# A change to a kernel

A Trainium2 kernel in Tile for eight cores. Each change is traced through the code before it is run; then its result is given, and at the end why.

## The inputs

From the reference program:

~~~python
D_MODEL = 1024
BATCH = 1
SEQ = 512
DEPTH = 2
N_HEADS_A = 8
D_COMP_A = 32
D_V_A = 2 * D_COMP_A
WIDTH_A = N_HEADS_A * D_V_A
ROPE_DIMS = D_COMP_A // 4
ROPE_THETA = 500000.0
Q_BLOCK = 128
WIDTH_B = 512
CONV_WIDTH = 31
N_GROUPS_C = 4
GROUP_C = 128
WIDTH_C = N_GROUPS_C * GROUP_C
N_BRANCH = 3
IN_WIDTH = 3 * WIDTH_A + 2 * WIDTH_B + WIDTH_C
D_FF = -(-8 * D_MODEL // (3 * 256)) * 256
EPS = 1e-6
kernel_name = 'hybrid_diffattn_conformer_fnet_gated'
_drawn_inputs = setup_float32
def setup_float32(seed: int = 0) -> dict:
    key = jax.random.key(0)
    ks = jax.random.split(key, 24)
    f32 = jnp.float32
    L, D = DEPTH, D_MODEL
    def nrm(k, shape, scale):
        return jax.random.normal(k, shape, f32) * scale
    return {
        'x': nrm(ks[0], (BATCH, SEQ, D), 1.0),
        'norm1_g': 1.0 + nrm(ks[1], (L, D), 0.02),
        'w_in': nrm(ks[2], (L, D, IN_WIDTH), D ** -0.5),
        'qnorm_g': 1.0 + nrm(ks[3], (L, D_COMP_A), 0.02),
        'knorm_g': 1.0 + nrm(ks[4], (L, D_COMP_A), 0.02),
        'lambda_q1': nrm(ks[5], (L, D_COMP_A), 0.1),
        'lambda_k1': nrm(ks[6], (L, D_COMP_A), 0.1),
        'lambda_q2': nrm(ks[7], (L, D_COMP_A), 0.1),
        'lambda_k2': nrm(ks[8], (L, D_COMP_A), 0.1),
        'subln_g': 1.0 + nrm(ks[9], (L, D_V_A), 0.02),
        'w_proj_a': nrm(ks[10], (L, WIDTH_A, D), WIDTH_A ** -0.5),
        'conv_w': nrm(ks[11], (L, CONV_WIDTH, WIDTH_B), CONV_WIDTH ** -0.5),
        'conv_b': nrm(ks[12], (L, WIDTH_B), 0.02),
        'conv_ln_g': 1.0 + nrm(ks[13], (L, WIDTH_B), 0.02),
        'conv_ln_b': nrm(ks[14], (L, WIDTH_B), 0.02),
        'w_proj_b': nrm(ks[15], (L, WIDTH_B, D), WIDTH_B ** -0.5),
        'w_proj_c': nrm(ks[16], (L, WIDTH_C, D), WIDTH_C ** -0.5),
        'w_gate': nrm(ks[17], (L, D, N_BRANCH * D), D ** -0.5),
        'b_gate': nrm(ks[18], (L, N_BRANCH * D), 0.02),
        'w_out': nrm(ks[19], (L, D, D), D ** -0.5),
        'norm2_g': 1.0 + nrm(ks[20], (L, D), 0.02),
        'w_ffn_in': nrm(ks[21], (L, D, 2 * D_FF), D ** -0.5),
        'w_ffn_out': nrm(ks[22], (L, D_FF, D), D_FF ** -0.5),
    }
def setup_float32(seed=0):
    import zlib
    import numpy as np
    out = dict(_drawn_inputs(seed))
    spreads = {}
    factors = {'qnorm_g': 4.694,
     'knorm_g': 6.361,
     'lambda_k2': 3.086,
     'subln_g': 4.676,
     'conv_b': 3.154,
     'conv_ln_g': 5.307,
     'conv_ln_b': 5.81,
     'b_gate': 8.0,
     'norm2_g': 3.223}
    for name, (base, spread) in spreads.items():
        noise = np.random.default_rng([zlib.crc32(name.encode()), seed]).standard_normal(out[name].shape)
        drawn = base * np.exp(spread * noise) if base else spread * noise
        out[name] = __import__('jax').numpy.asarray(drawn.astype(out[name].dtype))
    for name, factor in factors.items():
        out[name] = (out[name] * factor).astype(out[name].dtype)
    return out
def setup_inputs():
    return {k: jnp.asarray(v).astype(jnp.bfloat16) for k, v in setup_float32(0).items()}
~~~

## The kernel

This version passes the check below. Parts that the changes do not touch are left out, as marked.

~~~python
import math
import numpy as np
import ml_dtypes
import concourse.bass as bass
from concourse import mybir
AF = mybir.ActivationFunctionType
ALU = mybir.AluOpType
AX = mybir.AxisListType
BF = mybir.dt.bfloat16
F32 = mybir.dt.float32
I32 = mybir.dt.int32
EPS = 1e-6
# ... lines 13 to 15 left out
T = S // NC_
# ... lines 17 to 43 left out
def kernel(tc, ins, outs):
# ... lines 45 to 52 left out
    V, A, PE, GP = nc.vector, nc.scalar, nc.tensor, nc.gpsimd
    with tc.sbuf_pool(name="w", bufs=1) as wp, tc.sbuf_pool(name="wk", bufs=2) as wk, tc.sbuf_pool(name="w1", bufs=1) as w1, \
# ... lines 55 to 75 left out
        with tc.collective(replica_groups=G8, shared_outs=[t[:] for t in {id(t): t for t in rb.values()}.values()], sems=NSEM) as cc:
# ... lines 77 to 94 left out
            def load_win(l):
                w = W[l]["win"] = wp.tile([128, 8, 448], BF, name=f"win{l}", tag="win")
                wv = ins["w_in"][l].rearrange("(k p) f -> p k f", p=128)
                for i in range(5):
                    ld(out=w[:, :, 64 * i:64 * i + 64], in_=wv[:, :, bass.ds(pid * 64 + 512 * i, 64)])
                    if i == 1 and l == 0:
                        ld(out=xts[1][:], in_=xv[:, NB:2 * NB, :])
                        ld(out=cwt[:], in_=ins["conv_w"].rearrange("l t c -> (l t) c")[:, own64])
                        ld(out=rowq[:, 0:64], in_=ins["qnorm_g"].rearrange("l e -> (l e)").unsqueeze(0))
                        ld(out=rowq[:, 64:128], in_=ins["knorm_g"].rearrange("l e -> (l e)").unsqueeze(0))
# ... lines 105 to 160 left out
            ld(out=row[:, 0:128], in_=ins["subln_g"].rearrange("l e -> (l e)").unsqueeze(0))
            for i, n in enumerate(["lambda_q1", "lambda_k1", "lambda_q2", "lambda_k2"]):
                ld(out=row[:, 128 + 64 * i:192 + 64 * i], in_=ins[n].rearrange("l e -> (l e)").unsqueeze(0))
# ... lines 164 to 174 left out
            def run(g, n=10 ** 6):
                for _ in range(n):
                    if next(g, None) is None:
                        break
            def later(n, g):
                for _ in range(n):
                    yield 1
                yield from g
            def steps(g, n):
                for _ in range(n):
                    if next(g, None) is None:
                        return
                    yield 1
# ... lines 188 to 190 left out
            def par(*gens):
                gens = list(gens)
                while gens:
                    gens = [g for g in gens if next(g, None) is not None]
# ... lines 195 to 212 left out
            def spread(ps, h, b, P):
                for i in range(2):
                    PE.matmul(ps, h[:, i, b:b + 1].to_broadcast([128, P]), ident, start=(i == 0), stop=(i == 1))
            def bcast(h, n, dst):
                ps = sm_t([128, n * 128])
                for b in range(n):
                    spread(ps[:, b * 128:(b + 1) * 128], h, b, 128)
                A.activation(dst, ps[:], AF.Copy)
            warm = wk.tile([128, 1], F32, name="warm")
            V.memset(warm[:], 0.0)
            A.activation(warm[:], warm[:], AF.Exp)
            wz = wp.tile([128, 512], BF, name="wz")
            V.memset(wz[:], 0.0)
            def busy(ps, n):
                N = ps.shape[-1]
                for _ in range(n):
                    PE.matmul(ps, wz[:, 0:128], wz[:, 0:N], start=True, stop=True)
            psd = mm_t([128, 512])
            busy(psd[:], 8)
            psg = sm_t([128, 8], BF)
            PE.transpose(psg[:], smg[:], ident[0:8, 0:8])
            g1 = wp.tile([128, 8], F32, name="g1")
            V.tensor_copy(g1[:], psg[:])
            vxp = wp.tile([128, 4], F32, name="vxp")
            vx = wp.tile([128, 4], F32, name="vx0")
            rs0 = wp.tile([128, 4], F32, name="rs0")
            rbc0 = wp.tile([128, 512], F32, name="rbc0")
            wq_hi = w1.tile([128, 8, 128], BF, name="wq_hi")
            wq_lo = w1.tile([128, 8, 128], BF, name="wq_lo")
            w0 = W[0]["win"]
            def x_in(c):
                for h in range(2):
                    ps = at_t([128, 4, T], BF)
                    for k in range(4):
                        for b in range(NB):
                            PE.transpose(ps[:, k, b * 128:(b + 1) * 128], xts[c][:, b, (4 * h + k) * 128:(4 * h + k + 1) * 128], ident)
                    V.tensor_copy(rb["x3", c][:, 4 * h:4 * h + 4, :], ps[:])
            def x_g(c, ks):
                for k in ks:
                    if c or k > 5:
                        GP.tensor_scalar(rb["x2", 0, c][:, k, :], rb["x3", c][:, k, :], g1[:, k:k + 1], None, op0=ALU.mult)
                    else:
                        A.activation(rb["x2", 0, c][:, k, :], rb["x3", c][:, k, :], AF.Copy, scale=g1[:, k:k + 1])
            def x_stat(c, bs=range(NB)):
                for b in bs:
                    junk = wk.tile([128, 1024], BF, name="junk", tag="l1")
                    A.activation(junk[:], xts[c][:, b, :], AF.Square, accum_out=vxp[:, c * NB + b:c * NB + b + 1])
            def x_vx(c):
                V.tensor_scalar(vx[:, c * NB:(c + 1) * NB], vxp[:, c * NB:(c + 1) * NB], 1.0 / 1024, EPS, op0=ALU.mult, op1=ALU.add)
            def w_hilo(k):
                A.activation(wq_hi[:, k, :], w0[:, k, 0:128], AF.Copy, scale=g1[:, k:k + 1])
                if k in (3, 6):
                    wg_ = wk.tile([128, 128], F32, name="wg_")
                    GP.tensor_scalar(wg_[:], w0[:, k, 0:128], g1[:, k:k + 1], None, op0=ALU.mult)
                    GP.tensor_tensor(wq_lo[:, k, :], wg_[:], wq_hi[:, k, :], op=ALU.subtract)
                    return
                V.scalar_tensor_tensor(wq_lo[:, k, :], w0[:, k, 0:128], g1[:, k:k + 1], wq_hi[:, k, :], op0=ALU.mult, op1=ALU.subtract)
            gqk = wp.tile([128, 2, 4, 32], F32, name="gqk")
            def gqk_in():
# ... lines 272 to 279 stand in the diff
            sgt = wp.tile([128, 2, 64], F32, name="sgt")
            dgw = []
            def small_params():
                psm = sm_t([128, 32], BF)
                PE.transpose(psm[:], sm[:], ident[0:32, 0:32])
                V.tensor_copy(smT[:], psm[:])
                V.tensor_scalar(smh[:], psm[:], 0.5, None, op0=ALU.mult)
                V.tensor_copy(smT[0:64, 17:23], smT[64:128, 17:23])
                V.tensor_copy(smh[0:64, 17:23], smh[64:128, 17:23])
            taps = wp.tile([128, 2, 16], BF, name="taps")
            GP.memset(taps[64:128, :, 15:16], 0.0)
            def tap_params():
                pt = sm_t([128, 2, 31])
                for h in range(2):
                    PE.matmul(pt[64 * h:64 * h + 64].rearrange("p l t -> p (l t)"), cwt[:], ident[0:62, 0:62], start=True, stop=True)
                V.tensor_scalar(taps[0:64], pt[0:64, :, 0:31:2], 0.5, None, op0=ALU.mult)
                V.tensor_scalar(taps[64:128, :, 0:15], pt[64:128, :, 1:31:2], 0.5, None, op0=ALU.mult)
            def tap_diag(l):
                d = wp.tile([128, 16, 64], BF, name=f"dgw{l}")
                GP.tensor_tensor(d[:], eye2.unsqueeze(1).to_broadcast([128, 16, 64]),
                                 taps[:, l, :].unsqueeze(2).to_broadcast([128, 16, 64]), op=ALU.mult)
                dgw.append(d)
            def lam_params():
                prow = mm_t([128, 384])
                PE.matmul(prow[:], ones[0:1, :], row[:], start=True, stop=True)
                rowb = wk.tile([128, 384], F32, name="rowb", tag="l1")
                A.activation(rowb[:], prow[:], AF.Copy)
                yield 1
                lamp = wk.tile([128, 2, 64], F32, name="lamp")
                rl = rowb[:, 128:384].rearrange("p (i t e) -> p i t e", i=2, t=2)
                V.tensor_tensor(lamp[:], rl[:, :, 0], rl[:, :, 1], op=ALU.mult)
                lams = wk.tile([128, 4], F32, name="lams")
                V.tensor_reduce(lams[:], lamp[:].rearrange("p i (l e) -> p (i l) e", l=2), axis=AX.X, op=ALU.add)
                yield 1
                lame = wk.tile([128, 4], F32, name="lame")
                A.activation(lame[:], lams[:], AF.Exp)
                V.tensor_tensor(nlam[:], lame[:, 2:4], lame[:, 0:2], op=ALU.subtract)
                for l in range(2):
                    li = 0.8 - 0.6 * math.exp(-0.3 * l)
                    V.tensor_scalar(nlam[:, l:l + 1], nlam[:, l:l + 1], -li, None, op0=ALU.add)
                    V.tensor_scalar(sgt[:, l, :], rowb[:, 64 * l:64 * l + 64], 1.0 - li, None, op0=ALU.mult)
            xo = [wk.tile([128, T], F32, name=f"xo0_{c}", tag=f"xr{c}") for c in range(NC_)]
            def x_own():
# ... lines 323 to 325 left out
                for c in range(NC_):
                    A.activation(xo[c][:], ps[:, c * T:(c + 1) * T], AF.Copy)
# ... lines 328 to 331 left out
            rbc = [rbc0[:, c * T:(c + 1) * T] for c in range(NC_)]
# ... lines 333 to 345 left out
            def qk_sq(P1):
                sq = wk.tile([128, NB, 128], F32, name="qk_sq")
                A.activation(sq[:], P1[:], AF.Square)
                return sq
            def qk_chain(l, c, P1, sq, qk3):
# ... lines 351 to 355 left out
                def rope():
                    V.tensor_tensor(ra[:], t1[:, :, :, 0:8], cw[:, :, 0].unsqueeze(2).to_broadcast([128, NB, 4, 8]), op=ALU.mult)
                    yield 1
                    V.tensor_tensor(rb_[:], t1[:, :, :, 0:8], cw[:, :, 1].unsqueeze(2).to_broadcast([128, NB, 4, 8]), op=ALU.mult)
# ... lines 360 to 364 left out
                V.tensor_tensor(t1[:], P1[:].rearrange("p b (g e) -> p b g e", g=4),
                                gqk[:, l].unsqueeze(1).to_broadcast([128, NB, 4, 32]), op=ALU.mult)
# ... lines 367 to 374 left out
                V.scalar_tensor_tensor(ms[:], vxc[c].unsqueeze(2).to_broadcast([128, NB, 4]), EPS, ms[:], op0=ALU.mult, op1=ALU.add)
# ... lines 376 to 382 left out
                V.tensor_tensor(qf[:], t1[:].rearrange("p b g e -> p (b g) e"), rq[:].unsqueeze(2).to_broadcast([128, NB * 4, 32]), op=ALU.mult)
                yield 1
                qfv = qf[:].rearrange("p (b g) e -> p b g e", g=4)
                A.activation(qk3[:, :, :, 0:32], qfv, AF.Copy)
                A.activation(qk3[:, :, 0:2, 64:96], qfv[:, :, 0:2], AF.Copy)
                A.activation(qk3[:, :, 2:4, 32:64], qfv[:, :, 2:4], AF.Copy)
# ... lines 389 to 394 left out
            def tk(c, qk3):
                for t_, dstT in ((1, kT), (0, qT)):
                    pk = at_t([128, 2, T], BF)
                    for j in range(2):
                        for b in range(NB):
                            PE.transpose(pk[0:96, j, b * 128:(b + 1) * 128], qk3[:, b, 2 * t_ + j, :], ident)
                    if t_:
                        V.tensor_copy(dstT[0:96, :, c * T:(c + 1) * T], pk[0:96])
                    else:
                        A.activation(dstT[0:96, :, c * T:(c + 1) * T], pk[0:96], AF.Copy)
            def v_in(l, c):
                w, X = W[l], xin[c]
                Pv = mm_t([128, NB, 64])
                for b in range(NB):
                    for k in range(8):
                        PE.matmul(Pv[:, b, :], X[:, k, b * 128:(b + 1) * 128], w["win"][:, k, 128:192], start=(k == 0), stop=(k == 7))
                return Pv
            def v_post(c, Pv):
                V.tensor_tensor(vt[:, c * NB:(c + 1) * NB, 0:64], Pv[:], rsc[c].unsqueeze(2).to_broadcast([128, NB, 64]), op=ALU.mult)
            def glu_pe(l, c):
                w, X = W[l], xin[c]
                P3 = mm_t([128, T])
                for k in range(8):
                    PE.matmul(P3[:], w["win"][:, k, 192:320], X[:, k, :], start=(k == 0), stop=(k == 7))
                return P3
            def glu_a(c, P3):
                sg = wk.tile([128, T], F32, name="glu_s")
                V.tensor_tensor(sg[:], P3[:], rbc[c], op=ALU.mult)
                th = wk.tile([64, T], F32, name="glu_t")
                A.activation(th[:], sg[64:128, :], AF.Tanh, scale=0.5)
                return sg, th
            def glu_b(c, sg, th):
                V.scalar_tensor_tensor(gpad[0:64, 15 + c * T:15 + (c + 1) * T], th[:], 1.0, sg[0:64, :], op0=ALU.add, op1=ALU.mult)
                A.activation(gpad[64:128, 14 + c * T:14 + (c + 1) * T], gpad[0:64, 15 + c * T:15 + (c + 1) * T], AF.Copy)
            def four_in(l, c):
                four_act(c, four_pe(l, c))
            def four_pe(l, c, P2=None, bs=range(NB)):
                w, X = W[l], xin[c]
                P2 = P2 or mm_t([128, NB, 128])
                for b in bs:
                    for k in range(8):
                        PE.matmul(P2[:, b, :], X[:, k, b * 128:(b + 1) * 128], w["win"][:, k, 320:448], start=(k == 0), stop=(k == 7))
                return P2
            def four_act(c, P2):
                rs, b0 = rsc[c], c * NB
                for b in range(NB):
# ... lines 441 to 447 stand in the diff
                    yield 1
                cv = w1.tile([128, T], F32, name="cv")
                cvb = w1.tile([128, T], BF, name="cvb")
                cq = w1.tile([128, T], BF, name="cq")
                cbias = smT[:, 17 + l:18 + l]
                A.activation(cvb[:], P4[:], AF.Identity, bias=cbias)
                A.activation(cq[:], P4[:], AF.Square, bias=cbias)
                A.activation(cv[:], P4[:], AF.Identity, bias=cbias)
                cvs.append((cv, cvb, cq))
            def conv_stat(l, cvb, cq):
                pst = sm_t([128, NB, 2, 2])
                for b in range(NB):
                    f = slice(b * 128, b * 128 + 128)
                    PE.matmul(pst[:, b, 0, :], cvb[:, f], hsel, start=True, stop=True)
                    PE.matmul(pst[:, b, 1, :], cq[:, f], hsel, start=True, stop=True)
                cst = wk.tile([128, 8], F32, name="cst")
                li_ = V.tensor_copy(cst[:].rearrange("p (c b t) -> p c b t", c=2, b=NB), pst[:].rearrange("p b t c -> p c b t"))
                xchg(rb["cs", l][:], cst[:], repeat="R p f -> S p R f")
                held[:] = [li_]
                load_wfi(l)
                load_wfo(l)
            def fourier(l):
                P5 = mm_t([128, 512])
                for b in range(4):
                    PE.matmul(P5[:], ft[:, b, :], tab[:, b, :], start=(b == 0), stop=(b == 3))
                yield 1
                fab = w1.tile([128, 512], BF, name="fab")
                A.activation(fab[:], P5[:], AF.Copy)
                yield 1
                P6 = mm_t([128, 256])
                PE.matmul(P6[:], CcT, fab[:, 0:256], start=True, stop=False)
                PE.matmul(P6[:], nScT, fab[:, 256:512], start=False, stop=True)
                frp = wk.tile([128, 256], BF, name="frp")
                A.activation(frp[:], P6[:], AF.Copy)
                xchg(rb["fr", l][:], frp[:], repeat="R p f -> S p R f")
            def ln_chain(l):
                red = wk.tile([128, 8], F32, name="ln_red")
                V.tensor_reduce(red[:], rb["cs", l][:].rearrange("p r f -> p f r"), axis=AX.X, op=ALU.add)
                yield 1
                V.tensor_scalar(red[:], red[:], 1.0 / 512, None, op0=ALU.mult)
                yield 1
                rv = red[:].rearrange("p (b t) -> p b t", t=2)
                lv = wk.tile([128, 4], F32, name="ln_v")
                lrm = wk.tile([128, 8], F32, name="ln_m")
                V.tensor_tensor(lv[:], rv[:, :, 0], rv[:, :, 0], op=ALU.mult)
                yield 1
                V.tensor_tensor(lv[:], rv[:, :, 1], lv[:], op=ALU.subtract)
                yield 1
                V.tensor_scalar(lv[:], lv[:], 0.0, EPS, op0=ALU.max, op1=ALU.add)
                yield 1
                yield from rsqrt(lv[:], lrm[:, 0:4], 4)
                V.tensor_tensor(lrm[:, 4:8], rv[:, :, 0], lrm[:, 0:4], op=ALU.mult)
                yield 1
                yield from hilo(lnh, lrm[:], 8, 1.0)
            def ln_apply(l, cv):
                ps = sm_t([128, 2, T])
                for i in range(2):
                    for b in range(4):
                        spread(ps[64 * (b // 2):64 * (b // 2) + 64, i, (b % 2) * 128:(b % 2) * 128 + 128], lnh, 4 * i + b, 64)
                yn = w1.tile([128, T], F32, name="yn")
                V.tensor_tensor(yn[:], cv[:], ps[:, 0, :], op=ALU.mult)
                yield 1
                V.tensor_tensor(yn[:], yn[:], ps[:, 1, :], op=ALU.subtract)
                yield 1
                V.tensor_scalar(yn[:], yn[:], smh[:, 19 + l:20 + l], smh[:, 21 + l:22 + l], op0=ALU.mult, op1=ALU.add)
                yt = w1.tile([128, T], F32, name="yt")
                A.activation(yt[:], yn[:], AF.Tanh)
                yield 1
                for c in range(NC_):
                    p = slice(64 * c, 64 * c + 64)
                    V.scalar_tensor_tensor(pay_ab[c][64:128, :], yt[p, :], 1.0, yn[p, :], op0=ALU.add, op1=ALU.mult)
                    yield 1
            def attn_s(c, b, mx, pool):
                for j in range(2):
                    pS = pool([128, 512])
                    PE.matmul(pS[:], qT[0:96, j, (c * NB + b) * 128:(c * NB + b + 1) * 128], kT[0:96, j, :], start=True, stop=True)
                    V.tensor_reduce(mx[:, j, b:b + 1], pS[:], axis=AX.X, op=ALU.max)
                    yield 1
            def attn_m(c, mx):
                V.tensor_scalar(mxt[c][:, :, 0], mx[:].rearrange("p j b -> p (j b)"), -1.0, None, op0=ALU.mult)
                pq = sm_t([128, 2, T], BF)
                for j in range(2):
                    for b in range(NB):
                        PE.transpose(pq[96:128, j, b * 128:(b + 1) * 128], mxt[c][:, j * NB + b, :], ident)
                return pq
            def attn_r(c, pq):
                V.tensor_copy(qT[96:97, :, c * T:(c + 1) * T], pq[96:97])
            def attn_e(c, j, nb=0):
                pe_ = wk.tile([128, 4, T], BF, name=f"pexp{j}")
                for kp in range(2):
                    pT = at_t([128, 2, T])
                    if kp == 0:
                        busy(pT[:].rearrange("p a f -> p (a f)"), nb)
                    for i in range(2):
                        kb = 2 * kp + i
                        PE.matmul(pT[:, i, :], kT[0:97, j, kb * 128:(kb + 1) * 128], qT[0:97, j, c * T:(c + 1) * T], start=True, stop=True)
                    A.activation(pe_[:, 2 * kp:2 * kp + 2, :], pT[:], AF.Exp, scale=32 ** -0.5)
                return pe_
# ... lines 546 to 549 left out
            def attn_n(l, c, po, ab_):
# ... lines 551 to 556 left out
                V.tensor_tensor(aa[:], po[:, :, :, 0:64], rsm[:].unsqueeze(3).to_broadcast([128, NB, 2, 64]), op=ALU.mult)
# ... lines 558 to 563 left out
                for b in range(NB):
                    A.activation(asq[:, b, :], a0[:, b, :], AF.Square, accum_out=am[:, b:b + 1])
                a1 = wk.tile([128, NB, 64], F32, name="a1")
                V.tensor_tensor(a1[:], a0[:], sgt[:, l].unsqueeze(1).to_broadcast([128, NB, 64]), op=ALU.mult)
# ... lines 568 to 572 left out
                V.tensor_tensor(ab_[:], a1[:], ar[:].unsqueeze(2).to_broadcast([128, NB, 64]), op=ALU.mult)
# ... lines 574 to 581 left out
            def gate_pe(l, c, br, nb=0, po=False):
                P7 = ppo.tile([128, T], F32, name="po", tag="po") if po else at_t([128, T])
                busy(P7[:], nb)
# ... lines 585 to 587 left out
            def gate_post(l, c, br, P7):
                gz = wk.tile([128, T], F32, name="gz")
                V.tensor_tensor(gz[:], P7[:], rbc[c], op=ALU.mult)
                A.activation(gts[c][:, br, :], gz[:], AF.Tanh, scale=0.5, bias=smh[:, 11 + 3 * l + br:12 + 3 * l + br])
# ... lines 592 to 623 left out
            def wout(l, c, P8):
                for R in range(8):
                    PE.matmul(P8[:], W[l]["wo"][:, R, :], rb["mg", l, c][:, R, :], start=(R == 0), stop=(R == 7))
                xo2 = wk.tile([128, T], F32, name=f"xo2_{l}{c}", tag=f"xr{c}")
                V.scalar_tensor_tensor(xo2[:], P8[:], 0.5, xown[c], op0=ALU.mult, op1=ALU.add)
                x2p = wk.tile([128, T], BF, name="x2p")
                A.activation(x2p[:], xo2[:], AF.Copy, scale=smT[:, 9 + l:10 + l])
                xchg(rb["x2", l, c][:], x2p[:], repeat="R p f -> S p R f")
                return xo2
            def stat_sq(x):
                xsq = wk.tile([128, T], BF, name="xsq")
                A.activation(xsq[:], x, AF.Square)
# ... lines 636 to 653 left out
            def rstd_b(h, name):
                o = wp.tile([128, T], F32, name=f"rb_{name}")
                bcast(h, NB, o[:])
                return o
            def ffn_in(l, c, i, nb=0):
# ... lines 659 to 661 left out
                busy(pg[:].rearrange("p a f -> p (a f)"), nb)
# ... lines 663 to 667 left out
            def ffn_act(i, mid, pg, r2h):
# ... lines 669 to 672 left out
                A.activation(zt[0:M], zh[0:M], AF.Tanh)
# ... lines 674 to 678 left out
            def ffn_out(l, c, mid, last=[]):
                w = W[l]["wfo"]
                ao = wk.tile([128, 8, T] if l == 0 else [128, NB, 8, 128], BF, name=f"ao{l}", tag="ao")
                for q in range(4):
# ... lines 683 to 697 left out
                    else:
                        A.activation(o, pf[:], AF.Copy)
# ... lines 700 to 702 left out
                        xchg(rb["a2", l, c][:, :, b * 128:(b + 1) * 128], ao[:, b], rearrange="R p S f -> S p R f")
                if l == 0:
                    xchg(rb["a2", l, c][:], ao[:], rearrange="R p S f -> S p R f")
            def ffn_sum(l, c):
                l3 = mm_t([128, T])
                for R in range(8):
                    PE.matmul(l3[:], ident, rb["a2", l, c][:, R, :], start=(R == 0), stop=(R == 7))
                return l3
            def next_x(c, l3, r2h, xo2):
                l4 = wk.tile([128, T], F32, name="l4")
                V.scalar_tensor_tensor(l4[:], l3[:], 2.0, r2h[:], op0=ALU.mult, op1=ALU.mult)
                x3 = wk.tile([128, T], F32, name=f"x3o_{c}", tag=f"xr{c}")
                V.tensor_tensor(x3[:], l4[:], xo2[:], op=ALU.add)
                x3p = wk.tile([128, T], BF, name="x3p")
                i = A.activation(x3p[:], x3[:], AF.Copy, scale=smT[:, 8:9])
                xchg(rb["x3", c][:], x3p[:], repeat="R p f -> S p R f")
                return x3
            def tok_b(xo2):
                xb = wk.tile([128, T], BF, name="xb")
                A.activation(xb[:], xo2[:], AF.Copy)
                return xb
            def tok_x(xb):
                px = ppo.tile([128, NC_, NB, 128], BF, name="po", tag="po")
                for c in range(NC_):
                    for b in range(NB):
                        PE.transpose(px[:, c, b, :], xb[c][:, b * 128:(b + 1) * 128], ident)
                xk = wk.tile([128, NC_, NB, 128], F32, name="xtk", tag="rbx")
                A.activation(xk[:], px[:], AF.Copy)
                return [xk[:, c] for c in range(NC_)]
            def final(c, b, r2, xk):
                l3 = (at_t if b else mm_t)([128, 128])
                for R in range(8):
                    PE.matmul(l3[:], ident, rb["a2", 1, c][:, R, b * 128:(b + 1) * 128], start=(R == 0), stop=(R == 7))
                fo = wk.tile([128, 128], BF, name="fo")
                V.scalar_tensor_tensor(fo[:], l3[:], r2[:, b:b + 1], xk[:, b, :], op0=ALU.mult, op1=ALU.add)
                rfo = rb["mg", 1, c][:].rearrange("p r f -> p (r f)").rearrange("p (b r f) -> p b r f", b=NB, r=8)[:, b]
                xchg(rfo, fo[:], repeat="R p f -> S p R f")
                t0 = c * T + b * 128
                outs_q.append((t0, rfo))
            def flush(after=None):
                for t0, rfo in outs_q:
                    d = nc.sync.dma_start(out=out[0, t0:t0 + 128, :], in_=rfo.rearrange("p r f -> p (r f)"))
                    held[:] = [after] if after is not None else []
                    hold(d)
# ... lines 747 to 809 stand in the diff
                for i in (1, 2):
                    gate_post(l, *gs[i], P7[i])
                ya, yb = proj(l, 0)
                m0 = gated_ab(0, ya, yb)
                if l == 0:
                    gate_post(l, *gs[3], P7[3])
                merge(l, 0, m0, proj_c(l, 0))
                if l == 0:
                    run(gz(l, 1, [gate_pe(l, 1, br) for br in (1, 2)], 1))
                ya, yb = proj(l, 1)
                m0 = gated_ab(1, ya, yb)
                merge(l, 1, m0, proj_c(l, 1))
            def layer_tiles():
                return (w1.tile([128, 4, 128], BF, name="ft"), [w1.tile([128, T], BF, name=f"pay_ab{c}") for c in range(NC_)],
                        [w1.tile([128, 3, T], F32, name=f"gts{c}") for c in range(NC_)])
            def second_half(l):
                vr = [vr_t(f"{l}2{c}") for c in range(2)]
                xo2, sq = [], []
                P8 = [mm_t([128, T]) for c in range(2)]
                busy(P8[0][:], 4)
                xo2.append(wout(l, 0, P8[0]))
                sq.append(stat_sq(xo2[0][:]))
                busy(P8[1][:], 8)
                stat(sq[0], rb["s2", l, 0])
                xo2.append(wout(l, 1, P8[1]))
                sq.append(stat_sq(xo2[1][:]))
                xb = [tok_b(xo2[c]) for c in range(2)] if l else None
                mids = [wk.tile([128, 3, T], BF, name=f"mid{c}") for c in range(2)]
                pg0 = ffn_in(l, 0, 0, 2)
                run(rstd(rb["s2", l, 0], vr[0][0], vr[0][1], vr[0][2], 0.5))
                stat(sq[1], rb["s2", l, 1], at_t)
                if l == 0:
                    load_win(1)
                    load_wg(1)
                r2h = [rstd_b(vr[0][2], f"{l}20")]
                xk = tok_x(xb) if l else None
                r1 = rstd(rb["s2", l, 1], vr[1][0], vr[1][1], vr[1][2], 0.5)
                pg1 = ffn_in(l, 0, 1)
                A0 = [ffn_act(i, mids[0], pg, r2h[0]) for i, pg in ((0, pg0), (1, pg1))]
                run(A0[0], 1)
                par(A0[0], steps(r1, 2))
                pg2 = ffn_in(l, 0, 2)
                A0.append(ffn_act(2, mids[0], pg2, r2h[0]))
                run(A0[1], 1)
                run(r1, 3)
                par(A0[1], r1)
                run(A0[2], 1)
                r2h.append(rstd_b(vr[1][2], f"{l}21"))
                run(A0[2])
                pg0 = ffn_in(l, 1, 0)
                a0 = ffn_act(0, mids[1], pg0, r2h[1])
                run(a0, 1)
                fo = ffn_out(l, 0, mids[0])
                run(fo, 2)
                run(a0)
                run(fo)
                pg1 = ffn_in(l, 1, 1)
                pg2 = ffn_in(l, 1, 2)
                A1 = [ffn_act(1, mids[1], pg1, r2h[1]), ffn_act(2, mids[1], pg2, r2h[1])]
                if l:
                    run(A1[0], 2)
                    run(A1[1], 1)
                    run(A1[0])
                    final(0, 0, vr[0][1], xk[0])
                    run(A1[1])
                    final(0, 1, vr[0][1], xk[0])
                else:
                    par(A1[0], later(1, A1[1]))
                l3 = ffn_sum(l, 0) if l == 0 else None
                return xo2, vr, r2h, mids, xk, l3
            ft, pay_ab, gts = layer_tiles()
            x_in(0)
            x_stat(0, [0])
            for k in range(8):
# ... lines 884 to 936 stand in the diff
            fo = ffn_out(0, 1, mids[1])
            run(fo, 2)
            stat(stat_sq(x3[0][:]), rb["s3", 0])
            run(fo)
            xq = xin = [rb["x3", c][:] for c in range(2)]
            ft, pay_ab, gts = layer_tiles()
            vr3 = [vr_t(f"3{c}") for c in range(2)]
            vxc, rsc, rbc = [v[0][:] for v in vr3], [v[1][:] for v in vr3], []
            P1 = [qk_in(1, 0)]
            sq = [qk_sq(P1[0])]
            q3 = [q3_t(0), q3_t(1)]
            gl0 = glu_pe(1, 0)
            Pv0 = v_in(1, 0)
            rc = rstd(rb["s3", 0], *vr3[0], 1.0)
            run(rc, 2)
            qc = qk_chain(1, 0, P1[0], sq[0], q3[0])
            par(rc, steps(qc, 9))
            l3 = ffn_sum(0, 1)
            x3.append(next_x(1, l3, r2h[1], xo2[1]))
            sq3 = stat_sq(x3[1][:])
            rbc.append(rstd_b(vr3[0][2], "30")[:])
            run(qc, 3)
            four_in(1, 0)
            stat(sq3, rb["s3", 1])
            load_proj(1)
            load_wo(1)
            run(qc)
            P70 = [gate_pe(1, 0, 0)]
            tk(0, q3[0])
            P1.append(qk_in(1, 1))
            sq.append(qk_sq(P1[1]))
            rc = rstd(rb["s3", 1], *vr3[1], 1.0)
            run(rc, 2)
            qc = qk_chain(1, 1, P1[1], sq[1], q3[1])
            run(qc, 1)
            g0 = glu_a(0, gl0)
            run(gz(1, 0, P70))
            v_post(0, Pv0)
            glu_b(0, *g0)
            gl1 = glu_pe(1, 1)
            Pv1 = v_in(1, 1)
            P70 = [gate_pe(1, 0, br) for br in (1, 2)]
            par(rc, qc)
            rbc.append(rstd_b(vr3[1][2], "31")[:])
            four_in(1, 1)
            for br in (1, 2):
                gate_post(1, 0, br, P70[br - 1])
            g1_ = glu_a(1, gl1)
            tk(1, q3[1])
            xown = [x3[0][:], x3[1][:]]
            def fill1():
                v_post(1, Pv1)
            mixers(1, lambda: glu_b(1, *g1_), fill1)
# ... lines 990 to 995 left out
~~~

## The check

Each version is built for the chip and then run in the instruction-level simulator with its race detector on. The run must end, and the outputs must be finite and agree with the reference within bounds. A version can fail by a data race, a semaphore race, a deadlock, NaN or inf, wrong values, a read of memory that it has not written, or a refusal by the build. The simulator fills memory that was never written with NaN and refuses most reads of bytes that still belong to an earlier tile. Tile gives a tile its slot at its first write; tiles of one tag take their slots in the order in which the code first writes them, while other ready work may be reordered; a deadlock over slots is found when the kernel is built.

## Change 1, to the kernel above

~~~diff
--- before.py
+++ after.py
@@ -272,8 +272,8 @@
                 prow = sm_t([128, 128])
                 PE.matmul(prow[:], ones[0:1, :], rowq[:], start=True, stop=True)
                 for l in range(2):
-                    V.tensor_copy(gqk[:, l].rearrange("p (a b) e -> p a b e", a=2),
-                                  prow[:].rearrange("p (a l e) -> p l a e", a=2, l=2)[:, l].unsqueeze(2).to_broadcast([128, 2, 2, 32]))
+                    A.activation(gqk[:, l].rearrange("p (a b) e -> p a b e", a=2),
+                                 prow[:].rearrange("p (a l e) -> p l a e", a=2, l=2)[:, l].unsqueeze(2).to_broadcast([128, 2, 2, 32]), AF.Copy)
             smT = wp.tile([128, 32], F32, name="smT")
             smh = wp.tile([128, 32], F32, name="smh")
             nlam = wp.tile([128, 2], F32, name="nlam")
@@ -441,7 +441,6 @@
                     A.activation(ft[:, b0 + b, :], P2[:, b, :], AF.Copy, scale=rs[:, b:b + 1])
             def conv(l, cvs):
                 P4 = mm_t([128, T])
-                busy(P4[:], 3)
                 for j in range(16):
                     for c in range(2):
                         PE.matmul(P4[64 * c:64 * c + 64, :], dgw[l][:, j, :], gpad[:, 2 * j + c * T:2 * j + (c + 1) * T], start=(j == 0), stop=(j == 15))
@@ -747,63 +746,64 @@
                 outs_q.clear()
             outs_q = []
             lnh = wp.tile([128, 2, 8], BF, name="lnh")
-            def mixers(l, gl1, fill):
+            def mixers(l, gl1, fill, fill2=None):
                 mx = [wk.tile([128, 2, NB], F32, name=f"mx{c}") for c in range(2)]
                 run(attn_s(0, 0, mx[0], at_t))
                 gl1()
                 run(attn_s(0, 1, mx[0], at_t))
+                cvs = []
+                cg = conv(l, cvs)
+                if fill is None:
+                    run(cg, 3)
+                pq = attn_m(0, mx[0])
+                attn_r(0, pq)
                 if fill:
                     fill()
-                cvs = []
-                cg = conv(l, cvs)
-                run(cg, 9)
-                pq = attn_m(0, mx[0])
-                attn_r(0, pq)
+                run(cg, 3)
                 run(attn_s(1, 0, mx[1], at_t))
+                run(cg, 3)
+                pe0 = attn_e(0, 0)
+                if fill2:
+                    fill2()
+                run(cg, 3)
                 run(attn_s(1, 1, mx[1], at_t))
+                run(cg, 3)
+                pe1 = attn_e(0, 1)
                 run(cg)
                 cv, cvb, cq = cvs[0]
-                conv_stat(l, cvb, cq)
-                pe0 = attn_e(0, 0)
-                pq = attn_m(1, mx[1])
-                ln = ln_chain(l)
-                attn_r(1, pq)
-                run(ln, 6)
-                pe1 = attn_e(0, 1)
-                if l == 0:
-                    P2 = four_pe(l, 1, None, [0])
                 po0 = ppo.tile([128, NB, 2, 72], F32, name="po", tag="po")
                 attn_pv(0, 0, pe0, po0)
+                pq = attn_m(1, mx[1])
+                attn_r(1, pq)
                 pe0 = attn_e(1, 0)
                 attn_pv(0, 1, pe1, po0)
-                if l == 0:
-                    four_pe(l, 1, P2, [1])
+                conv_stat(l, cvb, cq)
                 ab0 = wk.tile([128, NB, 64], BF, name="attb")
                 ab1 = wk.tile([128, NB, 64], BF, name="attb")
                 n0 = attn_n(l, 0, po0, ab0)
-                par(steps(n0, 5), ln)
+                run(n0, 5)
                 pe1 = attn_e(1, 1)
                 if l == 0:
-                    four_act(1, P2)
-                la = ln_apply(l, cv)
+                    four_in(l, 1)
+                ln = ln_chain(l)
+                run(n0, 3)
                 po1 = ppo.tile([128, NB, 2, 72], F32, name="po", tag="po")
-                run(n0, 3)
-                run(la, 1)
                 attn_pv(1, 0, pe0, po1)
                 attn_pv(1, 1, pe1, po1)
                 f6 = fourier(l)
                 run(f6, 1)
                 n1 = attn_n(l, 1, po1, ab1)
                 gs = [(0, 0), (0, 1), (0, 2), (1, 0)] if l == 0 else [(1, 0), (1, 1), (1, 2)]
-                par(n0, steps(la, 2), later(2, steps(n1, 4)))
+                par(n0, steps(ln, 6))
+                par(ln, steps(n1, 5))
                 attn_out(l, 0, ab0)
-                run(la, 1)
+                la = ln_apply(l, cv)
+                par(n1, steps(la, 4))
                 send_ab(l, 0)
                 P7 = [gate_pe(l, *gs[0])]
-                run(f6, 1)
                 run(f6)
                 P7 += [gate_pe(l, c, br, po=(i == 3)) for i, (c, br) in enumerate(gs) if i]
-                par(n1, la)
+                run(la)
                 gate_post(l, *gs[0], P7[0])
                 attn_out(l, 1, ab1)
                 send_ab(l, 1)
@@ -884,53 +884,46 @@
                 w_hilo(k)
             x_stat(0, [1])
             x_vx(0)
+            x_in(1)
             P1 = [qk_in(0, 0)]
             gqk_in()
-            x_in(1)
             h0 = hl_t(4)
             xr = chain(rsqrt(vx[:], rs0[:], 4), hilo(h0, rs0[:], 4, 1.0))
-            x_stat(1, [0])
             sq = [qk_sq(P1[0])]
-            x_stat(1, [1])
+            x_stat(1)
             x_g(0, range(6, 8))
             x_g(1, range(8))
             P1.append(qk_in(0, 1))
             sq.append(qk_sq(P1[1]))
-            x_g(0, range(6))
             q3 = [q3_t(0), q3_t(1)]
             qc = [qk_chain(0, 0, P1[0], sq[0], q3[0])]
-            run(qc[0], 6)
+            run(qc[0], 11)
             x_vx(1)
-            par(steps(qc[0], 6), xr)
+            run(qc[0], 1)
+            x_g(0, range(6))
             qc.append(qk_chain(0, 1, P1[1], sq[1], q3[1]))
-            run(qc[0], 1)
+            par(later(2, qc[0]), steps(qc[1], 5), later(2, steps(xr, 3)))
+            tk(0, q3[0])
+            par(qc[1], xr)
+            Pv0 = v_in(0, 0)
+            tk(1, q3[1])
+            v_post(0, Pv0)
             tap_params()
-            bcast(h0, 4, rbc0[:])
-            lam = lam_params()
-            run(lam, 1)
             tap_diag(0)
             tap_diag(1)
-            Pv0 = v_in(0, 0)
-            gl0 = glu_pe(0, 0)
+            bcast(h0, 4, rbc0[:])
+            g_ = {}
             def glu0():
-                g0 = glu_a(0, gl0)
-                yield 1
-                v_post(0, Pv0)
-                yield 1
-                glu_b(0, *g0)
-            par(qc[0], qc[1], later(4, steps(lam, 1)), later(9, glu0()))
-            tk(0, q3[0])
-            four_in(0, 0)
-            tk(1, q3[1])
-            small_params()
-            gl1 = glu_pe(0, 1)
-            g1_ = glu_a(1, gl1)
-            def glu1():
-                glu_b(1, *g1_)
+                gl = [glu_pe(0, 0), glu_pe(0, 1)]
+                g_[0] = glu_a(0, gl[0])
+                g_[1] = gl[1]
             def fill0():
                 v_post(1, v_in(0, 1))
-                run(lam)
-            mixers(0, glu1, fill0)
+                g1_ = glu_a(1, g_[1])
+                glu_b(0, *g_[0])
+                small_params()
+                glu_b(1, *g1_)
+            mixers(0, glu0, fill0, lambda: run(lam_params()))
             x_own()
             xo2, vr, r2h, mids, _, l3 = second_half(0)
             x3 = [next_x(0, l3, r2h[0], xo2[0])]
~~~

### Trace

1. The diff, in its order.
 - `gqk_in`: the copy from PSUM `prow` to `gqk` moves from `V.tensor_copy` to `A.activation(..., AF.Copy)`.
 - `conv`: `busy(P4[:], 3)` is removed.
 - `mixers`: gains `fill2`. `conv` is cut into runs of 3, `attn_e`/`attn_pv` move, `conv_stat` and `ln_chain` come later, and `ln_apply` is regrouped. The pair `four_pe(l, 1, None, [0])` / `four_act(1, P2)` becomes `four_in(l, 1)`. Tags touched include mm, at, sm, po, pexp0 and pexp1.
 - Layer 0 prologue: `x_in(1)` moves up, `x_g(0, range(6))` moves down, and the `qc`, `xr`, `tk`, `tap_*` and `bcast` calls are reordered. `glu0`/`glu1`/`fill0` are rewritten, `lam_params` goes to `fill2`, `small_params` goes into `fill0`, and `four_in(0, 0)` is removed.

2. Is the new ScalarE copy legal? The output is `gqk[:, l]` as (128, 2, 2, 32) fp32 in SBUF. The input is a PSUM view with a step of 0 in its third dim. The Trainium skill's PSUM page lets ScalarE read PSUM in any dtype at element alignment. Partitions come from dim 0 on both sides. Trips l = 0 and l = 1 fill all 2 × 4 × 32 values, so this closes.

3. Does `conv` need the removed `busy`? Those matmuls used `start=True, stop=True` on the whole of `P4`. The real loop has `start=(j == 0)` for c = 0 on partitions 0-63 and c = 1 on 64-127. The two halves are different quadrants, so each j = 0 matmul clears only the has_written bits of its own quadrants, and trips j = 1..15 add. All of `P4` is written before the three activations read it. Closed.

4. Is `gpad` written before `conv` reads it in layer 0? The line `cg = conv(l, cvs)` only creates the generator. `if fill is None: run(cg, 3)` is not taken, because `fill0` and `fill1` are both passed.
 `gl1()` runs `glu0`, which leaves `g_[0]` and the PSUM tile in `g_[1]`. `fill0` then does `glu_a(1, g_[1])`, `glu_b(0, *g_[0])` and `glu_b(1, *g1_)`. Only then comes `run(cg, 3)`.
 In layer 1 `glu_b(0, *g0)` stands in the main text and `gl1` does chunk 1. Both chunks precede the first conv matmul. The padding columns are set in lines left out, which the diff does not touch.

5. Are conv's steps exhausted before `cvs[0]`? The generator yields once per j, so four `run(cg, 3)` calls take 12 of 16 and `run(cg)` takes the rest and appends `(cv, cvb, cq)`. `cv, cvb, cq = cvs[0]` follows. `cbias` reads `smT`, which `small_params` wrote in `fill0`. Closed.

6. Are the lambda values written before use? `fill2` is `lambda: run(lam_params())`, called after `pe0 = attn_e(0, 0)`. It writes `nlam` and `sgt` completely. Their readers are in `attn_n`, whose first `run(n0, 5)` is later. `fill2` takes an mm slot for `prow` while `P4` is open. The mm depth stands in lines left out, but `prow` is released by `A.activation(rowb[:], prow[:], AF.Copy)`, which does not wait on `P4`. The earlier code likewise opened `four_pe`'s mm tile only after `P4`, so the depth cannot be settled from that. However, `second_half` creates two `P8` tiles and the layer 1 prologue holds `gl0` and `Pv0` from `mm_t` together, with `Pv0` written while `gl0` is unread. Two slots therefore exist, enough for `P4` plus `prow`.

7. mm slots in `glu0` and `fill0`: `glu_pe(0, 0)` and `glu_pe(0, 1)` take two slots. `glu_a(0, gl[0])` frees the first with `V.tensor_tensor(sg[:], P3[:], rbc[c], ...)`. `v_in(0, 1)` takes a free slot and `v_post` frees it. `glu_a(1, ...)` frees the other, then `P4` comes. No reader waits on a later tile, so no cycle shows.

8. `vx`, `rs0`, `rbc0`: `x_vx(1)` precedes the first step of `xr`, and `qc[1]` is created after it. `par(qc[1], xr)` exhausts `xr`, so `rs0` and `h0` are complete before `v_post(0, Pv0)` and `bcast(h0, 4, rbc0[:])`. `glu_a` reads `rbc` later. `x_g(0, range(6))` and `x_g(1, range(8))` both precede `v_in(0, 0)`. Closed.

9. `attn_s(0, 0)` reads all of `kT[0:96, j, :]`; `tk(0, ...)` and `tk(1, ...)` both precede `mixers`. `qc[0]` finishes in the `par` before `tk(0, ...)`, and `qc[1]` in the next `par` before `tk(1, ...)`. `taps` is written by `tap_params()` before `tap_diag`. Chunk 1's row 96 of `qT` comes from `attn_r(1, pq)` before `attn_e(1, 0)`.

10. Does `send_ab(l, 0)` send a complete `pay_ab[0]`? `ln_apply` yields after the multiply, the subtract, the tanh, and each c. `steps(la, 4)` stops just after the c = 0 write to `pay_ab[0][64:128]`. `par(n0, ...)` completed `n0` before `attn_out(l, 0, ab0)`. `run(la)` then writes c = 1, and `attn_out(l, 1, ab1)` and its send follow. `ln` is exhausted by `par(ln, steps(n1, 5))` before `la` reads `lnh`.

11. Who now writes `ft` in layer 0? `four_act` writes `ft[:, b0 + b, :]` with `b0 = c * NB`, and `attn_pv`'s layout and `fourier` use four blocks over two chunks, so NB = 2.
 The old prologue called `four_in(0, 0)`, writing blocks 0 and 1; the old `mixers` wrote blocks 2 and 3 with `four_act(1, P2)`. The new `mixers` has `if l == 0: four_in(l, 1)`, so c = 1, b0 = 2, blocks 2 and 3. In the prologue the line `four_in(0, 0)` carries a minus, and no added line carries it.

12. Could blocks 0 and 1 be written under another call? `glu0` calls only `glu_pe` and `glu_a`. `fill0` calls `v_post`, `v_in`, `glu_a`, `glu_b` and `small_params`. `fill2` calls `lam_params`. `attn_*`, `conv` and `ln_chain` do not name `ft`. `four_in(1, 0)` and `four_in(1, 1)` stand after the second `layer_tiles()`, for layer 1's own tile. The hunk from 884 onward is contiguous up to `mixers(0, ...)`, so nothing is hidden between.

13. The read: `fourier(0)` runs `for b in range(4): PE.matmul(P5[:], ft[:, b, :], tab[:, b, :], ...)`. Trips b = 0 and b = 1 take their stationary operand from `ft[:, 0, :]` and `ft[:, 1, :]`, which nothing wrote. The tile is the first of `ft` in a `bufs=1` pool, so no earlier layer left data under that name. Trips b = 2 and 3 are sound. The result goes `P5` to `fab` to `P6` to `frp` and is exchanged to the peers.

14. Weighing. The slot and ordering suspicions close on the printed lines or show no cycle. The lost `four_in(0, 0)` is certain on every schedule: half of layer 0's `ft` is read without a write, first met at the b = 0 matmul in `fourier(0)`. The forecast is a read of memory never written; a NaN report would be the same fault seen one step later.

Verdict before the run: it reads memory that it has not written, or goes out of bounds (chance of passing: 3 in 100).

### Result

The version read memory that it had not written, or went out of bounds.

~~~text
concourse.bass_interp.WorkerFailure: Worker process crashed during simulation: 1 (exit code 1), 2 (exit code 1), 3 (exit code 1), 4 (exit code 1), 5 (exit code 1), 6 (exit code 1), 7 (exit code 1), 8 (exit code 1)
Worker 1 raised RuntimeError: Attempt to read data for sbuf tensor ft_242 (id: 65) accessed memory that's uninitialized
(The other workers' errors are in this exception's `raised`, and on stderr.)
~~~

## Trying a fix

Steps 11 to 13 found this fault: the unwritten SBUF tensor `ft_242` is layer 0's `ft`, which lost blocks 0 and 1 with `four_in(0, 0)`. The repair restores that one call after `v_post(0, Pv0)`, where `xr` is exhausted and `Pv0` has its reader.

~~~diff
--- before.py
+++ after.py
@@ -909,4 +909,5 @@
             tk(1, q3[1])
             v_post(0, Pv0)
+            four_in(0, 0)
             tap_params()
             tap_diag(0)
~~~

All four blocks of `ft` are then written before `fourier(0)`: two here, two by `four_in(l, 1)`. The scale comes from the completed statistics. The added mm tile is written after `Pv0` and read by its own two copies, waiting on nothing later. What remains is a fault in the reordered `mixers` that the early stop hid, such as a race, but this looks unlikely. Chance of passing: 90 in 100.

The patched version passed the check.

The run confirms that restoring `four_in(0, 0)` cures the fault and that the reordered `mixers` passes with it; the patched version was not run on a chip. The patch keeps the rest of the change and gives up one removal. By the printed lines the call could also stand beside `four_in(l, 1)` under `if l == 0:`; that placement was not run. That its scale is complete rests on left-out lines binding `rsc` in layer 0, which the forecast guessed at.

## Why change 1 failed

The rule that decides the case comes from the check's statement: a version can fail by a read of memory that it has not written. It follows that writing some blocks of a tile does not cover the others. Before the change, the prologue's own call for the first chunk protected the loop in `fourier`.

A chip would likely be harmed (not run): the matmul would take whatever bytes lie in that SBUF, and by the code the product passes through `fab` and `frp` to `xchg`, which sends it to the peers.

The trace in hindsight. Step 11 decided it, and step 13 held. One of its arguments does not rest on the printed lines. Step 11 says "`attn_pv`'s layout and `fourier` use four blocks over two chunks", but the body of `attn_pv` is not printed. NB = 2 follows instead from `conv_stat`, which splits the 8 columns of `cst` with `c=2, b=NB`, where t is 2 by the shape of `pst`. The value itself stands. Step 12's claim that `attn_*` does not name `ft` also goes beyond the printed lines, since the bodies of `attn_pv` and `attn_out` are not printed; the failing run agrees with it. Steps 6 and 7 on mm slots rest partly on an unprinted pool depth; the failing version already reached simulation, so no slot deadlock was found at build. Reads later than the failing one were not settled by that run; the patched version's pass shows no further fault in them under the check.

To carry over. When a change moves or regroups the calls that fill a tile piece by piece, list each piece's writer per layer and match it against the reader's whole loop, checking that every removed call reappears before that read.
